# Two-layer trunk: windowed gated mixing, then causal attention with gated residuals

A Trainium2 kernel in Tile, and a series of changes to it. Each change is traced through the code, then its result is given.

The kernel handles 2048 tokens in four chunks of 512. A first phase runs sixteen dense steps per chunk and, after every second chunk, twenty-one `run_block` steps that form q, k and v from seven block products. Operands are split into a high and a low float32r half, multiplied on the Tensor engine into PSUM, evacuated by the Scalar and Vector engines and stored to DRAM tiles; a second phase reads them back for attention and the output projections. Work that must wait is queued as closures in `todo` and `lag`, and `tick()` traces those that are due. Tile supplies the semaphores; what the code controls is the order in which tiles of a tag are first written, against the few slots of that tag.

## The inputs

The reference program's inputs, by name, type and shape:

~~~text
x: float32 [1, 2048, 1024]
p: float32 [2, 1, 2048, 256]
a_norm: float32 [1, 1024]
a_w_in: float32 [1, 1024, 2048]
a_w_group: float32 [1, 4, 256, 256]
a_scale: float32 [1, 1024]
a_w_out: float32 [1, 1024, 1024]
kv_norm: float32 [1024]
w_kv: float32 [1024, 2048]
k_norm: float32 [64]
b_norm: float32 [1, 1024]
b_w_in: float32 [1, 1024, 2048]
b_q_norm: float32 [1, 64]
b_w_out: float32 [1, 1024, 1024]
ple_w: float32 [2, 256, 1024]
ple_gate_w: float32 [2, 1024, 1024]
~~~

## The kernel

This version passes the check below. Parts that the changes do not touch are left out, as marked.

~~~python
from contextlib import ExitStack
import concourse.bass as bass
import concourse.tile as tile
from concourse import mybir
from concourse._compat import with_exitstack
from concourse.masks import make_identity
F32 = mybir.dt.float32
F32R = mybir.dt.float32r
AF = mybir.ActivationFunctionType
ALU = mybir.AluOpType
AX = mybir.AxisListType
P = 128
D = 1024
S = 2048
KT = D // P
NH = 16
HD = 64
PLE = 256
W5 = 512
NSUB = S // W5
EPS = 1e-6
WIN = (2, 4, 8, 16)
HALO = 16
def f(ap):
    return ap.bitcast(F32)
@with_exitstack
def trunk_kernel(ctx, tc, x, p, a_norm, a_w_in, a_w_group, a_scale, a_w_out, kv_norm, w_kv,
                 k_norm, b_norm, b_w_in, b_q_norm, b_w_out, ple_w, ple_gate_w, out):
    nc = tc.nc
    V, A, G, T = nc.vector, nc.scalar, nc.gpsimd, nc.tensor
    cp = ctx.enter_context(tc.tile_pool(name="cp", bufs=1))
    dram = ctx.enter_context(tc.tile_pool(name="dram", bufs=1, space=bass.MemoryType.DRAM))
    ident = cp.tile([P, P], F32, name="ident")
    make_identity(nc, ident)
    ones = cp.tile([P, 1], F32, name="ones")
    V.memset(ones, 1.0)
    neghalf = cp.tile([P, 8], F32, name="neghalf")
    V.memset(neghalf, -0.5)
    rcnt = cp.tile([P, 4, HALO], F32, name="rcnt")
    for g, w in enumerate(WIN):
# ... lines 41 to 43 left out
    g_a = cp.tile([P, KT], F32, name="g_a")
    gains = cp.tile([P, 3 * KT], F32, name="gains")
    g_s, g_b, g_kv = (gains[:, i * KT : (i + 1) * KT] for i in range(3))
    gqk = cp.tile([P, 1], F32, name="gqk")
    qscale = cp.tile([P, NSUB * 4, NH], F32, name="qscale")
    r2all = cp.tile([P, NSUB, 4], F32, name="r2all")
    epsall = cp.tile([P, NSUB, 4], F32, name="epsall")
    r2s = [r2all[:, s, :] for s in range(NSUB)]
    x2d = [[dram.tile([P, W5], F32, name=f"x2d{s}_{o}") for o in range(KT)] for s in range(NSUB)]
    x2p = [[dram.tile([P, 2, W5], F32, name=f"x2p{s}_{o}") for o in range(KT)] for s in range(NSUB)]
    zd = [[dram.tile([P, W5], F32, name=f"zd{s}_{o}") for o in range(KT)] for s in range(NSUB)]
    qd = [[dram.tile([P, 2, W5], F32, name=f"qd{s}_{m}") for m in range(NH // 2)] for s in range(NSUB)]
    kd = [[dram.tile([P, 2, W5], F32, name=f"kd{s}_{m}") for m in range(NH // 2)] for s in range(NSUB)]
    vd = [[dram.tile([8, P, 4, P], F32, name=f"vd{s}_{b}") for b in range(2)] for s in range(NSUB)]
    ve = [[dram.tile([4, W5], F32, name=f"ve{s}_{b}") for b in range(2)] for s in range(NSUB)]
    wod = [dram.tile([P, 2, 2, 4, P], F32, name=f"wod{o}") for o in range(KT)]
    wgd = [dram.tile([P, 2, 2, 4, P], F32, name=f"wgd{o}") for o in range(KT)]
    wzd = [dram.tile([P, 2, 2, 4, P], F32, name=f"wzd{o}") for o in range(KT)]
    wld = [dram.tile([P, 2, 2, P], F32, name=f"wld{o}") for o in range(KT)]
    wtd = {(kind, t, k): dram.tile([P, W5], F32, name=f"wt_{kind}{t}_{k}")
           for kind in "qkv" for t in (1, 2, 3, 4) for k in range(4)}
    def rsqrt_mean(out_ap, ss, n, pool, tag):
        w = ss.shape[-1]
        ms = pool.tile([P, w], F32, tag=tag + "ms", name="ms")
        G.tensor_scalar(out=ms, in0=ss, scalar1=1.0 / n, scalar2=EPS, op0=ALU.mult, op1=ALU.add)
        G.tensor_tensor(out=out_ap, in0=ms, in1=neghalf[:, 0:w], op=ALU.pow)
        return ms
    state = {"w": 0, "first": True, "u": 0, "d": 0}
    split_once = {}
    def load_w(pools, src, kts, c0, n, gain=None, kept=None, stay=lambda ins: ins):
        wpairs = pools
        units = []
        srcr = src.rearrange("(k q) n -> q k n", q=P)
        kk = min(W5 // n, kts)
        for k0 in range(0, kts, kk):
            state["u"] += 1
            pr = wpairs[state["u"] % 2].tile([P, 2, kk, n], F32R, tag="wpair", name="wpair")
            units.append(pr)
            if (kept, c0, k0) in split_once:
                nc.sync.dma_start(out=f(pr), in_=split_once[kept, c0, k0])
                continue
            raw = io.tile([P, kk, n], F32, tag="io", name="wraw")
            (nc.scalar if state["first"] else nc.sync).dma_start(out=raw, in_=srcr[:, k0 : k0 + kk, c0 : c0 + n])
            if gain is None:
                stay(A.copy(out=pr[:, 0], in_=raw))
                state["w"] += 1
                (G if state["w"] % 3 else V).tensor_tensor(out=pr[:, 1], in0=raw, in1=f(pr[:, 0]), op=ALU.subtract)
            else:
                for j in range(kk):
                    g = gain[:, k0 + j : k0 + j + 1]
                    A.activation(out=pr[:, 0, j], in_=raw[:, j], func=AF.Identity, scale=g)
                    V.scalar_tensor_tensor(out=pr[:, 1, j], in0=raw[:, j], scalar=g, in1=f(pr[:, 0, j]),
                                           op0=ALU.mult, op1=ALU.subtract)
            if kept is not None:
                d = split_once[kept, c0, k0] = dram.tile([P, 2, kk, n], F32, name=f"{kept}_{c0}_{k0}")
                nc.sync.dma_start(out=d, in_=f(pr))
        return units
    def load_block(pools, src, base, gain, kind, block):
        wpairs = pools
        units = []
        for k in range(4):
            state["u"] += 1
            pr = wpairs[state["u"] % 2].tile([P, 2, 1, W5], F32R, tag="wpair", name="wpair")
            units.append(pr)
            raw = io.tile([P, W5], F32, tag="io", name="wraw")
            if block in (1, 2, 3, 4):
                nc.sync.dma_start(out=raw, in_=wtd[kind, block, k])
                A.copy(out=pr[:, 0, 0], in_=raw)
                state["w"] += 1
                on_pool = kind != "k" and state["w"] % 2
                (G if on_pool else V).tensor_tensor(out=pr[:, 1, 0], in0=raw, in1=f(pr[:, 0, 0]),
                                                           op=ALU.subtract)
            else:
                row, half = {"11": (0, 0), "21": (4, 0), "22": (4, 1)}[block]
                col = base + (half ^ (kind == "v")) * W5
                nc.sync.dma_start(out=raw, in_=src[(row + k) * P : (row + k + 1) * P, col : col + W5])
                g = gain[:, row + k : row + k + 1]
                A.activation(out=pr[:, 0, 0], in_=raw, func=AF.Identity, scale=g)
                V.scalar_tensor_tensor(out=pr[:, 1, 0], in0=raw, scalar=g, in1=f(pr[:, 0, 0]),
                                       op0=ALU.mult, op1=ALU.subtract)
        return units
    def wst(units, kt, hl, c0, n=P):
        kk = units[0].shape[2]
        return units[kt // kk][:, hl, kt % kk, c0 : c0 + n]
    def product(pss_, units, acts, c0s, order=None, beside=(), begin=True, end=True):
        beside = iter(beside)
        order = order or range(len(acts))
        for kt in order:
            for ps, c0 in zip(pss_, c0s):
                T.matmul(ps, wst(units, kt, 0, c0), acts[kt][:, 0], start=(begin and kt == order[0]), stop=False)
                T.matmul(ps, wst(units, kt, 0, c0), acts[kt][:, 1], start=False, stop=False)
                T.matmul(ps, wst(units, kt, 1, c0), acts[kt][:, 0], start=False,
                         stop=(end and kt == order[-1]))
            next(beside, None)
        for _ in beside:
            pass
    io = ctx.enter_context(tc.tile_pool(name="io", bufs=10))
    act = ctx.enter_context(tc.tile_pool(name="act", bufs=22))
    wboth = ctx.enter_context(tc.tile_pool(name="wboth", bufs=6))
    psboth = ctx.enter_context(tc.tile_pool(name="psboth", bufs=2, space=bass.MemoryType.PSUM))
    def pair(nm):
        return act.tile([P, 2, W5], F32R, tag="act", name=nm)
    def load_q(c, h):
        qa = io.tile([P, W5], F32R, tag="io", name="qa")
        qb = io.tile([P, W5], F32R, tag="io", name="qb")
        rows = qd[c][h // 2][h % 2 * HD : (h % 2 + 1) * HD]
        for l in range(2):
            nc.sync.dma_start(out=f(qa)[l * HD : (l + 1) * HD], in_=rows[:, l])
            nc.sync.dma_start(out=f(qb)[(1 - l) * HD : (2 - l) * HD], in_=rows[:, l])
        return qa, qb
    def load_k(kc, h):
        kk = io.tile([P, W5], F32R, tag="io", name="kk")
        rows = kd[kc][h // 2][h % 2 * HD : (h % 2 + 1) * HD]
        for l in range(2):
            nc.sync.dma_start(out=f(kk)[l * HD : (l + 1) * HD], in_=rows[:, l])
        return kk
    def load_v(kc, h):
        vv = io.tile([P, 4, P], F32R, tag="io", name="vv")
        nc.sync.dma_start(out=f(vv), in_=vd[kc][h // 8][h % 8])
        return vv
    def stored(src):
        units = []
        for u in [src[:, 0], src[:, 1]] if len(src.shape) == 5 else [src]:
            pr = wboth.tile([P, 2, u.shape[2], P], F32R, tag="wpair", name="wpair")
            nc.sync.dma_start(out=f(pr), in_=u)
            units.append(pr)
        return units
    early = {"v": [], "s": []}
    with ExitStack() as st:
        wpair = st.enter_context(tc.tile_pool(name="wpair", bufs=6))
        wp = (wpair, wboth)
        t2 = st.enter_context(tc.tile_pool(name="t2", bufs=2))
        psd = st.enter_context(tc.tile_pool(name="psd", bufs=4, space=bass.MemoryType.PSUM))
        pst = st.enter_context(tc.tile_pool(name="pst", bufs=2, space=bass.MemoryType.PSUM))
        def dense():
            state["d"] += 1
            return (psd if state["d"] % 3 else psboth).tile([P, W5], F32, tag="psd", name="psd")
        def turned():
            return pst.tile([P, 4, P], F32, tag="pst", name="pst")
        def tmp(nm):
            return t2.tile([P, W5], F32, tag="tmp", name=nm, bufs=10)
        hp = st.enter_context(tc.tile_pool(name="hp", bufs=1))
        halo = [[hp.tile([P, HALO], F32, name=f"halo{o}_{i}") for i in range(2)] for o in range(KT)]
        for o in range(KT):
            V.memset(halo[o][0], 0.0)
        def bcast(r, nm, rb=None):
            ps = turned()
            for j in range(4):
                ins = T.transpose(ps[:, j, :], r[:, j : j + 1].to_broadcast([P, P]), ident)
                if j == 0:
                    tc.keep_in_program_order(ins)
            if rb is None:
                rb = t2.tile([P, W5], F32, tag="rb", name="rb" + nm, bufs=1)
            A.copy(out=rb, in_=ps.rearrange("q j t -> q (j t)"))
            return rb
        def split(pr, src, lo):
            A.copy(out=pr[:, 0], in_=src)
            lo.tensor_tensor(out=pr[:, 1], in0=src, in1=f(pr[:, 0]), op=ALU.subtract)
        late = []
        def settle():
            while late:
                late.pop(0)()
        chunk = [{"zs": {}, "m": {}, "fold": {}} for _ in range(NSUB)]
        def load_x(s, q):
            xs = chunk[s].setdefault("xs", [])
            xs.append([])
            for jp in range(2):
                xin = io.tile([P, 2, 2 * P], F32, tag="io", name="xin")
# ... lines 212 to 217 left out
        def prep(s):
            stay = (lambda ins: ins) if s else tc.keep_in_program_order
            xs, col = chunk[s]["xs"], chunk[s].setdefault("x", [])
            parts = t2.tile([P, 4, 4], F32, tag="parts", name="parts")
            def squares(q):
                for j in range(4):
                    stay(A.activation(out=tmp("junk")[:, 0 : 2 * P], in_=xs[q][j // 2][:, j % 2, :], func=AF.Square,
                                      accum_out=parts[:, q, j : j + 1]))
            def norm():
                r = t2.tile([P, 4], F32, tag="rx", name="rx")
                s2 = t2.tile([P, 2, 4], F32, tag="s2x", name="s2x")
                ss = t2.tile([P, 4], F32, tag="ssx", name="ssx")
                V.tensor_tensor(out=s2, in0=parts[:, 0:2], in1=parts[:, 2:4], op=ALU.add)
                V.tensor_tensor(out=ss, in0=s2[:, 0], in1=s2[:, 1], op=ALU.add)
                rsqrt_mean(r, ss, D, t2, "x")
                chunk[s]["r"] = r
# ... lines 234 to 255 left out
        def load_first(g):
            srcr = a_w_in[0].rearrange("(k q) n -> q k n", q=P)
            wz0["c0"] = D + g * 256
            for q in range(4):
                load_x(0, q)
                raw = (t2.tile([P, 2, 256], F32, tag="t4", name="wraw", bufs=3) if q < 3
                       else io.tile([P, 2, 256], F32, tag="io", name="wraw"))
                (nc.sync if q else nc.scalar).dma_start(out=raw, in_=srcr[:, 2 * q : 2 * q + 2, wz0["c0"] : wz0["c0"] + 256])
                wz0["raw"].append(raw)
        def first_weights(q):
            raw = wz0["raw"][q]
            state["u"] += 1
            pr = wp[state["u"] % 2].tile([P, 2, 2, 256], F32R, tag="wpair", name="wpair")
# ... lines 269 to 275 left out
            def store():
                d = split_once["wi", wz0["c0"], 2 * q] = dram.tile([P, 2, 2, 256], F32, name=f"wz0_{q}")
                nc.sync.dma_start(out=d, in_=f(pr))
# ... lines 279 to 284 left out
            def behind():
                for kt in range(KT):
                    next(lead, None)
                    if kt == 4:
                        wg.extend(load_w(wp, a_w_group[0, 3], 2, 0, 256, stay=tc.keep_in_program_order))
                    if kt > 2:
                        next(folded, None)
                    yield
                yield from folded
# ... lines 294 to 302 left out
                def load(raw=raw, p0=p0):
                    nc.sync.dma_start(
                        out=raw.rearrange("q e (k n) -> q (e k) n", k=2),
                        in_=a_w_in[0].rearrange("(k q) n -> q k n", q=P)[:, p0 : p0 + 4, g * 256 : (g + 1) * 256])
                load()
            return raws, wg
        def fold(g, raws, wg):
            units = chunk[0].setdefault("wu", {})[g] = []
            wts = []
            def across(i):
                pt = turned()
                for ct in range(2):
                    for e in range(2):
                        T.transpose(pt[:, 2 * ct + e, :], raws[i][:, e, ct * P : (ct + 1) * P], ident)
                wt = pair("wt")
                split(wt, pt.rearrange("q j t -> q (j t)"), V)
                wts.append(wt)
            def mapped(i):
# ... lines 321 to 330 left out
                pr = wp[state["u"] % 2].tile([P, 2, 2, 256], F32R, tag="wpair", name="wpair")
# ... lines 332 to 337 left out
                d = split_once["wi", g * 256, 2 * i] = dram.tile([P, 2, 2, 256], F32, name=f"wu_{g}_{i}")
# ... lines 339 to 367 left out
        def run_u(s, g, wu):
# ... lines 369 to 371 left out
            for k in range(2):
                o = 2 * g + k
                ub = t2.tile([P, HALO + W5], F32, tag="ub", name="ub", bufs=2)
# ... lines 375 to 378 left out
                while sh < win:
                    nx = t2.tile([P, HALO + W5], F32, tag="us", name="us", bufs=2)
# ... lines 381 to 387 left out
                if s == 0:
                    t0 = t2.tile([P, HALO], F32, tag="t0", name="t0")
# ... lines 390 to 396 left out
                else:
                    split(pr, po, V)
        def whole(prs, nm, place=None):
            ts = []
            for pr in prs:
                ts.append((place or tmp)(nm))
                G.tensor_tensor(out=ts[-1], in0=f(pr[:, 0]), in1=f(pr[:, 1]), op=ALU.add)
            return ts
# ... lines 405 to 419 left out
        def residual(s, ts, pss2):
            ck = chunk[s]
            for t, ps in zip(ts, pss2):
                V.tensor_tensor(out=t, in0=ps, in1=t, op=ALU.add)
            for t in ts:
                pr = pair("x1")
                split(pr, t, V)
                ck.setdefault("x1", []).append(pr)
        def fetch_p(s):
            chunk[s]["pin"] = pin = [io.tile([P, 2, PLE], F32, tag="io", name="pin") for _ in range(2)]
            for e in range(2):
                t0 = s * W5 + e * 2 * P
                nc.sync.dma_start(out=pin[e], in_=p[0, 0, t0 : t0 + 2 * P, :].rearrange("(j q) n -> q j n", q=P))
# ... lines 433 to 442 left out
        def run_g(s, b, wg, wl):
# ... lines 444 to 448 left out
            def turning():
                for kt in range(KT):
                    if kt in (3, 6) and s % 2 == 0:
                        next(chunk[s]["nxt"], None)
                    yield
# ... lines 454 to 458 left out
            for k in range(2):
                V.tensor_tensor(out=sgs[k], in0=pls[k], in1=sgs[k], op=ALU.mult)
                V.tensor_tensor(out=ts[k], in0=sgs[k], in1=ts[k], op=ALU.add)
            for k in range(2):
                o, t = 2 * b + k, ts[k]
# ... lines 464 to 467 left out
            for k in range(2):
                o, t = 2 * b + k, ts[k]
                sq = tmp("sq")
                A.activation(out=sq, in_=t, func=AF.Square)
                if o:
                    na = t2.tile([P, W5], F32, tag="acc", name="acc")
                    G.tensor_tensor(out=na, in0=ck["acc"], in1=sq, op=ALU.add)
                    sq = na
                ck["acc"] = sq
        def norm2(s):
            ck = chunk[s]
            if "r2" not in ck:
                ps = turned()
                for j in range(4):
                    T.matmul(ps[:, 0, j : j + 1], ck["acc"][:, j * P : (j + 1) * P], ones, start=True, stop=True)
                ss = t2.tile([P, 4], F32, tag="ssx", name="ss2")
                A.copy(out=ss, in_=ps[:, 0, 0:4])
                ms = rsqrt_mean(r2s[s], ss, D, t2, "x")
                G.tensor_scalar(out=epsall[:, s, :], in0=ms, scalar1=EPS, scalar2=None, op0=ALU.mult)
                ck["r2"] = r2s[s]
        def rj(s, j):
            return chunk[s]["r2"][:, j : j + 1]
        def out_tile(kind, s, b, j):
            if kind == "v" and s == NSUB - 1 and b:
                both = f(pair("vl"))
                chunk[s].setdefault("vl", {})[j] = both[:, 1]
                return both[:, 0]
            return tmp("vr" if kind == "v" else "qs")
        nth = [0]
        couple = [{"banks": {}, "sums": {}, "next": {}} for _ in range(NSUB // 2)]
        clock, todo, lag = [0], [], []
        def later(k, fn):
            todo.append((clock[0] + k, fn))
        def tick():
            clock[0] += 1
            for item in [t for t in todo if t[0] <= clock[0]]:
                todo.remove(item)
                item[1]()
            for _ in range(2 if len(lag) > 3 and clock[0] % 2 else 1):
                if lag and lag[0][0] <= clock[0]:
                    lag.pop(0)[1]()
        def load_left(e, name, ks):
            cp_ = couple[e // 2]
            for k in ks:
                pr = pair(name)
                src = x2p[e + 1][4 + k] if name == "a22" else x2p[e][k + (4 if name == "a12" else 0)]
                nc.sync.dma_start(out=f(pr), in_=src)
                cp_.setdefault(name, []).append(pr)
        def fetch(s, o):
            t = io.tile([P, W5], F32, tag="io", name="xsum")
            nc.sync.dma_start(out=t, in_=x2d[s][o])
            return t
        def put(e, name, t, lo):
            pr = pair(name)
            split(pr, t, lo)
            couple[e // 2].setdefault(name, []).append(pr)
        def sum12(e, k):
            a21, a22, a11 = fetch(e + 1, k), fetch(e + 1, 4 + k), fetch(e, k)
            G.tensor_tensor(out=a22, in0=a21, in1=a22, op=ALU.add)
            put(e, "s1", a22, V)
            V.tensor_tensor(out=a11, in0=a22, in1=a11, op=ALU.subtract)
            put(e, "s2", a11, G)
        def sum4(e, k):
            s2, a12 = couple[e // 2]["s2"][k], fetch(e, 4 + k)
            G.tensor_tensor(out=a12, in0=a12, in1=f(s2[:, 0]), op=ALU.subtract)
            V.tensor_tensor(out=a12, in0=a12, in1=f(s2[:, 1]), op=ALU.subtract)
            put(e, "s4", a12, G)
        def sum3(e, k):
            a11, a21 = fetch(e, k), fetch(e + 1, k)
            G.tensor_tensor(out=a11, in0=a11, in1=a21, op=ALU.subtract)
            put(e, "s3", a11, V)
        def run_block(e, kind, block, ws):
# ... lines 540 to 543 left out
            for i in range(4):
# ... lines 545 to 559 left out
                elif block == 2:
                    V.tensor_tensor(out=sums[i], in0=ps, in1=sums[i], op=ALU.add)
                elif block == 1:
                    V.tensor_tensor(out=nexts[i], in0=ps, in1=sums[i], op=ALU.add)
                elif block == "21":
                    final(kind, e, first, i, ps, None)
                elif block == "22":
                    final(kind, e, second, i, ps, sums[i])
# ... lines 568 to 571 left out
                if kind != "k" and block in (3, 4) and i % 2 and "nxt" in chunk[e + 1]:
                    next(chunk[e + 1]["nxt"], None)
                tick()
        def final(kind, s, b, j, ps, more):
            t = out_tile(kind, s, b, j)
            r2 = r2s[s][:, j : j + 1]
            eps = epsall[:, s, j : j + 1]
            if kind == "v":
                if more is None:
                    A.activation(out=t, in_=ps, func=AF.Identity, scale=r2)
                else:
                    V.tensor_tensor(out=t, in0=ps, in1=more, op=ALU.add)
                    A.activation(out=t, in_=t, func=AF.Identity, scale=r2)
                later(1, lambda: values(s, b, j, t))
                return
            if more is None:
                A.copy(out=t, in_=ps)
            else:
                V.tensor_tensor(out=t, in0=ps, in1=more, op=ALU.add)
            keyed(s, kind, b, j, t, eps)
        def values(s, b, j, vr):
            last = s == NSUB - 1 and b
            queue = nc.sync if last else nc.scalar
            vrs, parts = chunk[s].setdefault(("vr", b), {}), chunk[s].setdefault(("vs", b), {})
            vr8 = vr.rearrange("q (h d) -> q h d", d=HD)
            if last:
                vs = chunk[s]["vl"][j]
            else:
                nth[0] += 1
                tag = "tmp" if nth[0] % 3 else "us"
                vs = t2.tile([P, W5], F32, tag=tag, name="vs", bufs=10 if tag == "tmp" else 2)
            vrs[j], parts[j] = vr, vs
            queue.dma_start(out=ve[s][b][j : j + 1], in_=vr[P - 1 : P])
            def rows(stay=lambda ins: ins):
                for lo, hi in ((0, 112), (112, P - 1)):
                    stay(queue.dma_start(out=vs[lo + 1 : hi + 1], in_=vr[lo:hi]))
            def first(j, stay=lambda ins: ins):
                vs = parts[j]
                if j:
                    stay(queue.dma_start(out=vs[0:1], in_=vrs[j - 1][P - 1 : P]))
                elif s:
                    stay(queue.dma_start(out=vs[0:1], in_=ve[s - 1][b][3:4]))
                else:
                    V.memset(vs[0:1], 0.0)
            if last:
                early["s"].append((j, lambda: (rows(tc.keep_in_program_order), first(j, tc.keep_in_program_order))))
                early["v"].append((j, lambda: differences(s, b, j, vr8, vs.rearrange("q (h d) -> q h d", d=HD))))
                return
            rows()
            for i in (j, j + 1):
                if i in parts and (not i or i - 1 in vrs):
                    first(i)
                    both = [a[i].rearrange("q (h d) -> q h d", d=HD) for a in (vrs, parts)]
                    later(4, lambda i=i, both=both: differences(s, b, i, *both))
        def differences(s, b, j, vr, vs):
            if s == NSUB - 1 and b:
                stay = tc.keep_in_program_order
                vv = pair("vv").rearrange("q e (g n) -> q (e g) n", n=2 * HD).rearrange("q h (e d) -> q h e d", d=HD)
            else:
                stay = lambda ins: ins
                vv = t2.tile([P, 8, 2, HD], F32R, tag="t4", name="vv", bufs=3)
            stay(G.tensor_tensor(out=vs, in0=vs, in1=vr, op=ALU.subtract))
            stay(A.copy(out=vv[:, :, 0, :], in_=vs))
            stay(V.tensor_tensor(out=vv[:, :, 1, :], in0=vs, in1=f(vv[:, :, 0, :]), op=ALU.subtract))
            stay(nc.sync.dma_start(
                out=vd[s][b][:, :, j, :].rearrange("h q n -> q h n"), in_=f(vv).rearrange("q h e d -> q h (e d)")))
        def keyed(s, kind, b, j, qs, eps):
            qs = qs.rearrange("q (h d) -> q h d", d=HD)
            sq = t2.tile([P, 8, HD], F32, tag="ub", name="sqq", bufs=2)
            A.activation(out=sq, in_=qs, func=AF.Square)
            ss = t2.tile([P, 8], F32, tag="ssq", name="ssq", bufs=14)
            V.tensor_reduce(out=ss, in_=sq, op=ALU.add, axis=AX.X)
            V.tensor_scalar(out=ss, in0=ss, scalar1=1.0 / HD, scalar2=eps, op0=ALU.mult, op1=ALU.add)
            def root(out_ap):
                G.tensor_tensor(out=out_ap, in0=ss, in1=neghalf, op=ALU.pow)
            if kind == "q":
                later(8, lambda: root(qscale[:, 4 * s + j, 8 * b : 8 * b + 8]))
                turn_heads(s, kind, b, j, qs)
                return
            rq = t2.tile([P, 8], F32, tag="rq", name="rq", bufs=10)
            root(rq)
            def normed():
                wide = rq.unsqueeze(2).to_broadcast([P, 8, HD])
                tc.keep_in_program_order(V.tensor_tensor(out=qs, in0=qs, in1=wide, op=ALU.mult))
                turn_heads(s, kind, b, j, qs)
            later(6, normed)
        def turn_heads(s, kind, b, j, rows_j):
            rows = chunk[s].setdefault((kind, b), {})
            rows[j] = rows_j
            if j % 2 == 0:
                return
            def finish(m):
                pt = turned()
                for i in range(4):
                    ins = T.transpose(
                        pt[:, i, :],
                        rows[j - 1 + i % 2][:, 2 * (m + i // 2) : 2 * (m + i // 2) + 2, :].rearrange("q h d -> q (h d)"),
                        ident)
                    if i == 0:
                        tc.keep_in_program_order(ins)
                pt = pt.rearrange("q j t -> q (j t)")
                hl = t2.tile([P, 2, W5], F32R, tag="t4", name="hl", bufs=3)
                if kind == "k":
                    split(hl, pt, V)
                else:
                    A.activation(out=hl[:, 0], in_=pt, func=AF.Identity, scale=gqk)
                    V.scalar_tensor_tensor(out=hl[:, 1], in0=pt, scalar=gqk, in1=f(hl[:, 0]),
                                           op0=ALU.mult, op1=ALU.subtract)
                dst = kd if kind == "k" else qd
                for e in range(2):
                    nc.sync.dma_start(out=dst[s][4 * b + m + e][:, :, (j - 1) * P : (j + 1) * P],
                                      in_=f(hl)[:, :, e * 2 * P : (e + 1) * 2 * P])
                if s == NSUB - 1 and not b and j == 3 and not m:
                    if kind == "q":
                        early["q"] = load_q(s, 0)
                    else:
                        early["k"] = [load_k(s, 0), load_k(s - 1, 0)]
            for m in (0, 2):
                lag.append((clock[0] + 2, lambda m=m: finish(m)))
        def turn_rows(dst, rows):
            n = rows.shape[0]
            pt = turned()
            T.transpose(pt[:, 0, :n], rows, ident[:n, :n])
            return A.copy(out=dst, in_=pt[:, 0, :n])
        def load_gains(vs, dst):
            rows = t2.tile([len(vs) * KT, P], F32, tag="grow", name="grow", bufs=1)
            for i, v in enumerate(vs):
                (nc.scalar if state["first"] else nc.sync).dma_start(
                    out=rows[i * KT : (i + 1) * KT], in_=v.rearrange("(k q) -> k q", q=P))
            return turn_rows(dst, rows)
        def load_head_gains():
            rows = t2.tile([2, P], F32, tag="hrow", name="hrow", bufs=1)
            for i, v in enumerate((k_norm, b_q_norm[0])):
                for e in range(2):
                    nc.sync.dma_start(out=rows[i : i + 1, e * HD : (e + 1) * HD], in_=v.rearrange("(o d) -> o d", o=1))
            gs = t2.tile([P, 2], F32, tag="gs", name="gs", bufs=1)
            turn_rows(gs, rows)
            V.scalar_tensor_tensor(out=gqk, in0=gs[:, 1:2], scalar=-(HD ** -0.5), in1=gs[:, 0:1],
                                   op0=ALU.mult, op1=ALU.mult)
        steps = []
        for s in range(NSUB):
            for g in (3, 2, 1, 0):
                def load(g=g, s=s, z=0):
                    if not s and z and g < 3:
                        chunk[0]["fold"][g] = load_fold(g)
                    if not s and not z:
                        return (None,)
                    return (load_w(wp, a_w_in[0], KT, z * D + g * 256, 256, g_a, "wi"),)
                steps.append((lambda load=load: load(z=1), lambda *w, s=s, g=g: run_z(s, g, *w)))
# ... lines 721 to 733 left out
                        def load(wsrc=wsrc, base=base, gain=gain, kind=kind, block=block):
                            return (load_block(wp, wsrc, base, gain, kind, block),)
                        steps.append((load, lambda *w, e=s - 1, kind=kind, block=block: run_block(e, kind, block, *w)))
        def combine(kind, src, base, gain, k):
            half = []
            for row in (k, 4 + k):
                raw = f(t2.tile([P, 2, W5], F32R, tag="t4", name="craw", bufs=3))
# ... lines 741 to 752 left out
        def keep(src, kts, k0, o, dst, gain=None):
            raw = io.tile([P, kts, P], F32, tag="io", name="kraw")
            nc.sync.dma_start(out=raw, in_=src.rearrange("(k q) n -> q k n", q=P)[:, k0 : k0 + kts, o * P : (o + 1) * P])
            pr = t2.tile([P, 2, kts, P], F32R, tag="t4", name="kpair", bufs=3)
            if gain is None:
                split(pr, raw, G)
            else:
                for j in range(kts):
                    g = gain[:, k0 + j : k0 + j + 1]
                    A.activation(out=pr[:, 0, j], in_=raw[:, j], func=AF.Identity, scale=g)
                    V.scalar_tensor_tensor(out=pr[:, 1, j], in0=raw[:, j], scalar=g, in1=f(pr[:, 0, j]),
                                           op0=ALU.mult, op1=ALU.subtract)
            nc.sync.dma_start(out=dst, in_=f(pr))
        kept = []
# ... lines 767 to 775 left out
        aside = {}
        for i, combo in enumerate(combos):
            aside[i // 6, (8, 9, 10, 12, 13, 14)[i % 6]] = [combo]
        places = [(s, i) for s in (2, 3) for i in (8, 9, 9, 10, 10, 11, 11, 12, 13, 14)]
        for s in (1, 3):
            places += [(s, 16 + i) for i in range(1, 13) for _ in range(2 - i % 2)]
        for place, fn in zip(places, kept):
            aside.setdefault(place, []).append(fn)
        assert len(places) == len(kept)
        turned_gain = load_gains([a_norm[0]], g_a)
        load_first(3)
        chunk[0]["fold"][3] = load_fold(3)
        tc.keep_in_program_order(turned_gain)
        state["first"] = False
        ready = [(None,)]
        place = [(s, n) for s in range(NSUB) for n in range(37 if s % 2 else 16)]
        for i, (_, run) in enumerate(steps):
            s, step = place[i]
            n = step - 16
            if step == 10:
                fetch_p(s)
            if n in (1, 2, 3, 4):
# ... lines 798 to 806 left out
            if n == 15:
                load_left(s - 1, "a22", range(4))
            if s % 2 and step in (13, 14):
                load_left(s - 1, "a11", (2 * step - 26, 2 * step - 25))
            if s % 2 and step in (15, 16):
                load_left(s - 1, "a12", (2 * step - 30, 2 * step - 29))
            if s == NSUB - 1 and n in (18, 19, 20):
                for o in (2 * n - 36, 2 * n - 35):
                    pr = pair("xz")
                    nc.sync.dma_start(out=f(pr), in_=x2p[s][o])
                    chunk[s].setdefault("xz", []).append(pr)
            if s % 2:
                quarter = n - 14
            else:
                quarter = step - 11
            if s + 1 < NSUB and 0 <= quarter < 4:
                load_x(s + 1, quarter)
                if "nxt" not in chunk[s]:
                    chunk[s]["nxt"] = prep(s + 1)
            ahead_of = 3 if step >= 14 and s % 2 else 2
            while len(ready) < ahead_of and i + len(ready) < len(steps):
                ready.append(steps[i + len(ready)][0]())
            if i + 1 == len(steps):
                early["w"] = stored(wzd[0])
            run(*ready.pop(0))
            for _ in range(4 if n < 0 else 0):
                tick()
            if not i:
                load_gains([a_scale[0], b_norm[0], kv_norm], gains)
                load_head_gains()
            if n == 8 or s % 2 and not step:
                norm2(s - (not step))
            for fn in aside.pop((s, step), []):
                fn()
        assert not aside
        while todo or lag:
            tick()
        early["v"] = [fn for _, fn in sorted(early["v"], key=lambda a: a[0])]
        early["s"] = [fn for _, fn in sorted(early["s"], key=lambda a: a[0])]
        settle()
    with ExitStack() as st:
        kap = st.enter_context(tc.tile_pool(name="kap", bufs=1))
        ppool = st.enter_context(tc.tile_pool(name="ppool", bufs=12))
        t2 = st.enter_context(tc.tile_pool(name="s2", bufs=2))
        psa = st.enter_context(tc.tile_pool(name="psa", bufs=2, space=bass.MemoryType.PSUM))
        pso = st.enter_context(tc.tile_pool(name="pso", bufs=2, space=bass.MemoryType.PSUM))
        psl = st.enter_context(tc.tile_pool(name="psl", bufs=2, space=bass.MemoryType.PSUM))
        NK = 4
        kaps = [kap.tile([P, W5], F32, name=f"kap{i}") for i in range(NK)]
        zeros = kap.tile([P, 1], F32, name="zeros")
        V.memset(zeros, 0.0)
        ahead = kap.tile([P, W5], F32, name="ahead")
# ... lines 859 to 863 left out
        def soon(k, fn):
            if tail[0]:
                fn()
                return lambda: None
            item = (now[0] + k, len(due), fn)
            due.append(item)
            def force():
                if item in due:
                    due.remove(item)
                    fn()
            return force
        def settle(n=None):
            while due and (n is None or min(due, key=lambda d: d[0])[0] <= n):
                item = min(due, key=lambda d: d[0])
                due.remove(item)
                item[2]()
        def stay(ins):
            return ins if tail[0] else tc.keep_in_program_order(ins)
        def load_ends(c):
            raw = t2.tile([8, W5], F32, tag="tmp", name="ends", bufs=4)
            for b in range(2):
                nc.sync.dma_start(out=raw[4 * b : 4 * b + 4], in_=ve[c][b])
            def turned():
                pt = psa.tile([P, 4, 8], F32, tag="psa", name="psae")
                for m in range(4):
                    T.transpose(pt[:, m, :], raw[:, m * P : (m + 1) * P], ident[0:8, 0:8])
                en = t2.tile([P, NH // 2, 4], F32, tag="en", name="en")
                A.copy(out=en.rearrange("q (b m) j -> q m b j", b=2), in_=pt.rearrange("q m (b j) -> q m b j", b=2))
                ends[c] = en
            return turned
        def front(st, j):
            w = (j + 1) * P if st["diag"] else W5
            r0 = W5 - w
            ps = psl.tile([P, W5], F32, tag="psl", name="psl")
# ... lines 898 to 904 left out
            def scan():
                pp = ppool.tile([P, W5], F32, tag="pp", name="pp")
# ... lines 907 to 915 left out
        def turn(st, kt):
            j0 = kt if st["diag"] else 0
            pt = psa.tile([P, W5], F32, tag="psa", name="psa")
# ... lines 919 to 926 left out
        def gather(st, kt):
            cs = slice((kt if st["diag"] else 0) * P, W5)
            if st["diag"] and kt == 0:
                st["o"].append(pso.tile([P, W5], F32, tag="pso", name="pso"))
# ... lines 931 to 933 left out
            if st["last"] and kt == 3:
                half, os, c, h2 = st["h"] % 2, st["os"], st["c"], st["h"] // 2
                mine, other = slice(half * HD, (half + 1) * HD), slice((1 - half) * HD, (2 - half) * HD)
                def gated():
                    zt = t2.tile([P, W5], F32, tag="zt", name="zt", bufs=1)
                    nc.sync.dma_start(out=zt, in_=zd[c][h2])
                    for j in range(4):
                        js = slice(j * P, (j + 1) * P)
                        stay(A.activation(out=os[:, js], in_=os[:, js], func=AF.Identity,
                                          bias=ends[c][:, h2, j : j + 1]))
                    G.tensor_tensor(out=os, in0=os, in1=zt, op=ALU.mult)
# ... lines 945 to 949 left out
        def dense():
            if tail[0] and tail[0] % 4:
                tail[0] += 1
                return psl.tile([P, W5], F32, tag="psl", name="psdt")
            if tail[0]:
                tail[0] += 1
            return psboth.tile([P, W5], F32, tag="psd", name="psd")
        def piecewise(ps, units, acts, c0):
            n = len(acts)
            for kt in range(n):
                T.matmul(ps, wst(units, kt, 0, c0), acts[kt][:, 0], start=(kt == 0), stop=False)
                yield
                T.matmul(ps, wst(units, kt, 0, c0), acts[kt][:, 1], start=False, stop=False)
                yield
                T.matmul(ps, wst(units, kt, 1, c0), acts[kt][:, 0], start=False, stop=(kt == n - 1))
                yield
        def pair_up(c):
            if len(ogs[c]) < len(outs[c]):
                os = outs[c][len(ogs[c])]
                pr = pair("og")
                stay(A.copy(out=pr[:, 0], in_=os))
                soon(1, lambda: V.tensor_tensor(out=pr[:, 1], in0=os, in1=f(pr[:, 0]), op=ALU.subtract))
                ogs[c].append(pr)
        def gate_z(c):
# ... lines 974 to 978 left out
            ps = (psl if "w" in early else psa).tile([P, 4, P], F32, tag="psl" if "w" in early else "psa", name="psar")
            for j in range(4):
                T.transpose(ps[:, j, :], r2s[c][:, j : j + 1].to_broadcast([P, P]), ident)
            rb = kap.tile([P, W5], F32, tag="rb", name="rb")
            A.copy(out=rb, in_=ps.rearrange("q j t -> q (j t)"))
            for o in range(KT):
# ... lines 985 to 987 left out
                zr = t2.tile([P, W5], F32, tag="tmp", name="zr", bufs=4)
                V.tensor_tensor(out=zr, in0=ps, in1=rb, op=ALU.mult)
                def silu(o=o, zr=zr):
                    sg = t2.tile([P, W5], F32, tag="tmp", name="sgz", bufs=4)
                    stay(A.activation(out=sg, in_=zr, func=AF.Sigmoid))
                    G.tensor_tensor(out=zr, in0=zr, in1=sg, op=ALU.mult)
                    nc.sync.dma_start(out=zd[c][o], in_=zr)
# ... lines 995 to 997 left out
        POSTZ = 8 * 24
        POST = 8 * 24 + 8 * 31 + 2
        def post(c):
            pin = t2.tile([P, 4, PLE], F32, tag="pin", name="pin", bufs=1)
# ... lines 1002 to 1006 left out
            for o in range(KT):
                wo = stored(wod[o])
                xr = t2.tile([P, W5], F32, tag="tmp", name="xr", bufs=4)
# ... lines 1010 to 1014 left out
                def halves(pr=pr, xr=xr):
                    stay(A.copy(out=pr[:, 0], in_=xr))
                    G.tensor_tensor(out=pr[:, 1], in0=xr, in1=f(pr[:, 0]), op=ALU.subtract)
# ... lines 1018 to 1020 left out
            for k in range(2):
                pt = psa.tile([P, W5], F32, tag="psa", name="psap")
# ... lines 1023 to 1031 left out
            for o in range(KT):
# ... lines 1033 to 1036 left out
                sg = t2.tile([P, W5], F32, tag="tmp", name="sg", bufs=4)
# ... lines 1038 to 1044 left out
                def finish(o=o, sg=sg, summed=summed):
                    summed()
                    pt = psa.tile([P, 4, P], F32, tag="psa", name="psao")
                    for j in range(4):
                        T.transpose(pt[:, j, :], sg[:, j * P : (j + 1) * P], ident)
                    ot = t2.tile([P, 4, P], F32, tag="ot", name="ot", bufs=1)
# ... lines 1051 to 1062 left out
        def beside(c):
            if c < NSUB - 1:
                yield from post(c + 1)
                return
            for cz in range(c, -1, -1):
                yield from gate_z(cz)
# ... lines 1069 to 1076 left out
        LAG_T, LAG_G = 6, 8
        AHEAD = 4
# ... lines 1079 to 1081 left out
        def begin(i):
            c, h, kc = slots[i]
            if kc == c:
                if h == 1:
                    early["ends"] = load_ends(c)
                os = head["os"] if h % 2 else t2.tile([P, W5], F32, tag="os", name="os", bufs=9)
# ... lines 1088 to 1138 left out
_INS = ['x', 'p', 'a_norm', 'a_w_in', 'a_w_group', 'a_scale', 'a_w_out', 'kv_norm', 'w_kv', 'k_norm',
        'b_norm', 'b_w_in', 'b_q_norm', 'b_w_out', 'ple_w', 'ple_gate_w']
_OUTS = [((1, 2048, 1024), 'float32')]
def kernel(**inputs):
# ... lines 1143 to 1149 left out
    for name in _INS:
        a = _np.ascontiguousarray(inputs[name])
        arrays[f"in_{name}_dram"] = a
        args.append(nc.dram_tensor(f"in_{name}_dram", a.shape, _mybir.dt.from_np(a.dtype), kind="ExternalInput").ap())
    for i, (shape, dtype) in enumerate(_OUTS):
        dt = _mybir.dt.from_np(_np.dtype(dtype))
        args.append(nc.dram_tensor(f"out_{i}_dram", shape, dt, kind="ExternalOutput").ap())
# ... lines 1157 to 1162 left out
~~~

## The check

Each version is built for the chip and then run in the instruction-level simulator with its race detector on. The run must end, and the outputs must be finite and agree with the reference within bounds. A version can fail by a data race (a PSUM bank conflict among them), a semaphore race, a deadlock, NaN or inf, wrong values, a read of memory that it has not written, or a refusal by the build. The simulator fills memory that was never written with NaN and refuses most reads of bytes that still belong to an earlier tile. Tile gives a tile its slot at its first write; tiles of one tag take their slots in the order in which the code first writes them, while other ready work may be reordered; a deadlock over slots is found when the kernel is built.

## Change 1, to the kernel above

~~~diff
--- before.py
+++ after.py
@@ -816,7 +816,7 @@
                     nc.sync.dma_start(out=f(pr), in_=x2p[s][o])
                     chunk[s].setdefault("xz", []).append(pr)
             if s % 2:
-                quarter = n - 14
+                quarter = n - 15
             else:
                 quarter = step - 11
             if s + 1 < NSUB and 0 <= quarter < 4:
@@ -827,14 +827,14 @@
             while len(ready) < ahead_of and i + len(ready) < len(steps):
                 ready.append(steps[i + len(ready)][0]())
             if i + 1 == len(steps):
+                early["q"] = load_q(NSUB - 1, 0)
+                lag.append((clock[0], lambda: early.update(k=[load_k(NSUB - 1, 0), load_k(NSUB - 2, 0)])))
                 early["w"] = stored(wzd[0])
             run(*ready.pop(0))
-            for _ in range(4 if n < 0 else 0):
-                tick()
             if not i:
                 load_gains([a_scale[0], b_norm[0], kv_norm], gains)
                 load_head_gains()
-            if n == 8 or s % 2 and not step:
+            if n == 1 or s % 2 and not step:
                 norm2(s - (not step))
             for fn in aside.pop((s, step), []):
                 fn()
~~~

The change moves odd-chunk `load_x` one step later and `norm2` to `n == 1`, drops the four `tick()` calls per dense step, and adds `load_q`/`load_k` at the last step. Two things are to be checked: whether every `tmp` tile awaited in `todo` or `lag` has its readers traced before its slot's next tile, and whether the added loads follow their `qd` and `kd` writes.

`values` is traced one tick after `final`, and `differences` four ticks after that. `run_block` ticks once per row. Without the dense loop's calls, nothing ticks from chunk 1's last block until chunk 3's first. The four v rows that close chunk 1 therefore leave all four `differences` in `todo`. Their `nth` counts are consecutive, one is a multiple of 3, and so one `vs` sits in `us`, which has two slots.

Chunk 2's `run_u` asks for `us` in `while sh < win:`. The second `nx` finds one slot held by the first `nx` and the other by `vs`. `run_u` stops, the PSUM banks of the steps behind it stay full, later matmuls stop, the twelve `wpair` slots stay held and `wraw` tiles fill `io`. The later `kraw` loads of chunk 2 queue behind them, their `kpair` tiles wait in `t4`, and the `vv` of `differences` stands behind those. Only the reads that fill `vv` free `vs`, so the circle is closed.

The added `load_q` and `load_k` stand in chunk 3's last step, behind this circle.

Verdict: it deadlocks.

Result: the version deadlocked.

~~~text
DeadlockException: Deadlock detected!
Tile ub_7403 (needed by I-7404, InstTensorCopy from kernel.py::375) is waiting for a slot of tag 'ub' (without tag= or offset=, a tile's tag is its name) of pool 't2' (bufs=2); all of that tag's slots are held by ub_7241, ub_7257.
Tile us_7247 (needed by I-7248, InstTensorTensor from kernel.py::382) is waiting for a slot of tag 'us' (without tag= or offset=, a tile's tag is its name) of pool 't2' (bufs=2); all of that tag's slots are held by us_7245, vs_7062.
Tile wraw_7836 (needed by I-7837, InstDMACopy from kernel.py::86) is waiting for a slot of tag 'io' of pool 'io' (bufs=10); all of that tag's slots are held by wraw_7658, wraw_7663, wraw_7668, wraw_7673, wraw_7752, wraw_7757, wraw_7762, wraw_7767, wraw_7826, wraw_7831.
[cut]
~~~

## Change 2, to the kernel above

~~~diff
--- before.py
+++ after.py
@@ -47,7 +47,6 @@
     gqk = cp.tile([P, 1], F32, name="gqk")
     qscale = cp.tile([P, NSUB * 4, NH], F32, name="qscale")
     r2all = cp.tile([P, NSUB, 4], F32, name="r2all")
-    epsall = cp.tile([P, NSUB, 4], F32, name="epsall")
     r2s = [r2all[:, s, :] for s in range(NSUB)]
     x2d = [[dram.tile([P, W5], F32, name=f"x2d{s}_{o}") for o in range(KT)] for s in range(NSUB)]
     x2p = [[dram.tile([P, 2, W5], F32, name=f"x2p{s}_{o}") for o in range(KT)] for s in range(NSUB)]
@@ -67,7 +66,6 @@
         ms = pool.tile([P, w], F32, tag=tag + "ms", name="ms")
         G.tensor_scalar(out=ms, in0=ss, scalar1=1.0 / n, scalar2=EPS, op0=ALU.mult, op1=ALU.add)
         G.tensor_tensor(out=out_ap, in0=ms, in1=neghalf[:, 0:w], op=ALU.pow)
-        return ms
     state = {"w": 0, "first": True, "u": 0, "d": 0}
     split_once = {}
     def load_w(pools, src, kts, c0, n, gain=None, kept=None, stay=lambda ins: ins):
@@ -110,8 +108,7 @@
                 nc.sync.dma_start(out=raw, in_=wtd[kind, block, k])
                 A.copy(out=pr[:, 0, 0], in_=raw)
                 state["w"] += 1
-                on_pool = kind != "k" and state["w"] % 2
-                (G if on_pool else V).tensor_tensor(out=pr[:, 1, 0], in0=raw, in1=f(pr[:, 0, 0]),
+                (G if state["w"] % 2 else V).tensor_tensor(out=pr[:, 1, 0], in0=raw, in1=f(pr[:, 0, 0]),
                                                            op=ALU.subtract)
             else:
                 row, half = {"11": (0, 0), "21": (4, 0), "22": (4, 1)}[block]
@@ -482,8 +479,7 @@
                     T.matmul(ps[:, 0, j : j + 1], ck["acc"][:, j * P : (j + 1) * P], ones, start=True, stop=True)
                 ss = t2.tile([P, 4], F32, tag="ssx", name="ss2")
                 A.copy(out=ss, in_=ps[:, 0, 0:4])
-                ms = rsqrt_mean(r2s[s], ss, D, t2, "x")
-                G.tensor_scalar(out=epsall[:, s, :], in0=ms, scalar1=EPS, scalar2=None, op0=ALU.mult)
+                rsqrt_mean(r2s[s], ss, D, t2, "x")
                 ck["r2"] = r2s[s]
         def rj(s, j):
             return chunk[s]["r2"][:, j : j + 1]
@@ -503,9 +499,8 @@
             for item in [t for t in todo if t[0] <= clock[0]]:
                 todo.remove(item)
                 item[1]()
-            for _ in range(2 if len(lag) > 3 and clock[0] % 2 else 1):
-                if lag and lag[0][0] <= clock[0]:
-                    lag.pop(0)[1]()
+            if lag and lag[0][0] <= clock[0]:
+                lag.pop(0)[1]()
         def load_left(e, name, ks):
             cp_ = couple[e // 2]
             for k in ks:
@@ -575,7 +570,6 @@
         def final(kind, s, b, j, ps, more):
             t = out_tile(kind, s, b, j)
             r2 = r2s[s][:, j : j + 1]
-            eps = epsall[:, s, j : j + 1]
             if kind == "v":
                 if more is None:
                     A.activation(out=t, in_=ps, func=AF.Identity, scale=r2)
@@ -588,7 +582,7 @@
                 A.copy(out=t, in_=ps)
             else:
                 V.tensor_tensor(out=t, in0=ps, in1=more, op=ALU.add)
-            keyed(s, kind, b, j, t, eps)
+            keyed(s, kind, b, j, t, r2)
         def values(s, b, j, vr):
             last = s == NSUB - 1 and b
             queue = nc.sync if last else nc.scalar
@@ -635,21 +629,20 @@
             stay(V.tensor_tensor(out=vv[:, :, 1, :], in0=vs, in1=f(vv[:, :, 0, :]), op=ALU.subtract))
             stay(nc.sync.dma_start(
                 out=vd[s][b][:, :, j, :].rearrange("h q n -> q h n"), in_=f(vv).rearrange("q h e d -> q h (e d)")))
-        def keyed(s, kind, b, j, qs, eps):
+        def keyed(s, kind, b, j, qs, scale):
             qs = qs.rearrange("q (h d) -> q h d", d=HD)
             sq = t2.tile([P, 8, HD], F32, tag="ub", name="sqq", bufs=2)
-            A.activation(out=sq, in_=qs, func=AF.Square)
-            ss = t2.tile([P, 8], F32, tag="ssq", name="ssq", bufs=14)
+            A.activation(out=sq, in_=qs, func=AF.Square, scale=scale)
+            ss = t2.tile([P, 8], F32, tag="ssq", name="ssq", bufs=8)
             V.tensor_reduce(out=ss, in_=sq, op=ALU.add, axis=AX.X)
-            V.tensor_scalar(out=ss, in0=ss, scalar1=1.0 / HD, scalar2=eps, op0=ALU.mult, op1=ALU.add)
-            def root(out_ap):
-                G.tensor_tensor(out=out_ap, in0=ss, in1=neghalf, op=ALU.pow)
+            rq = t2.tile([P, 8], F32, tag="rq", name="rq", bufs=10)
+            rsqrt_mean(rq, ss, HD, t2, "q")
             if kind == "q":
-                later(8, lambda: root(qscale[:, 4 * s + j, 8 * b : 8 * b + 8]))
+                G.tensor_scalar(out=qscale[:, 4 * s + j, 8 * b : 8 * b + 8], in0=rq, scalar1=scale, scalar2=-1.0,
+                                op0=ALU.mult, op1=ALU.mult)
                 turn_heads(s, kind, b, j, qs)
                 return
-            rq = t2.tile([P, 8], F32, tag="rq", name="rq", bufs=10)
-            root(rq)
+            G.tensor_scalar(out=rq, in0=rq, scalar1=scale, scalar2=None, op0=ALU.mult)
             def normed():
                 wide = rq.unsqueeze(2).to_broadcast([P, 8, HD])
                 tc.keep_in_program_order(V.tensor_tensor(out=qs, in0=qs, in1=wide, op=ALU.mult))
@@ -776,9 +769,8 @@
         aside = {}
         for i, combo in enumerate(combos):
             aside[i // 6, (8, 9, 10, 12, 13, 14)[i % 6]] = [combo]
-        places = [(s, i) for s in (2, 3) for i in (8, 9, 9, 10, 10, 11, 11, 12, 13, 14)]
-        for s in (1, 3):
-            places += [(s, 16 + i) for i in range(1, 13) for _ in range(2 - i % 2)]
+        places = [(1, 16 + i) for i in range(1, 21)] + [(s, i) for s in (2, 3) for i in (8, 9, 9, 10, 10, 11, 11, 12, 13, 14)]
+        places += [(3, 16 + i) for i in range(1, 17)]
         for place, fn in zip(places, kept):
             aside.setdefault(place, []).append(fn)
         assert len(places) == len(kept)
@@ -816,7 +808,7 @@
                     nc.sync.dma_start(out=f(pr), in_=x2p[s][o])
                     chunk[s].setdefault("xz", []).append(pr)
             if s % 2:
-                quarter = n - 14
+                quarter = n - 15
             else:
                 quarter = step - 11
             if s + 1 < NSUB and 0 <= quarter < 4:
~~~

The change drops `epsall`, has `keyed` square scaled rows and rescale the root by `r2`, with a factor -1.0 in `qscale`, and retimes `lag`, `places` and `load_x`. Two things are to be checked: whether `lag` at one entry per tick lets held `tmp` tiles free for later ones, and whether `qscale` times `gqk` carries the sign that the scores need.

`turn_heads` appends two entries to `lag` for every two rows, and `run_block` calls `tick()` after every row, so over the blocks one entry per tick drains what the rows add. Its `finish` asks for a `pst` bank and a `t4` slot, never for `tmp`. The dense steps still tick four times each. Held rows do get their readers.

For the second place, let m be the mean square of an unscaled row. `Square` with `scale=scale` gives r2²·m, `rsqrt_mean` gives (r2²·m + EPS)^-0.5, and the multiplication by `r2` gives (m + EPS/r2²)^-0.5. Since `r2` is the root of `ms` to the power -1, EPS/r2² is the EPS·`ms` that `epsall` held, so the magnitude is kept.

The sign is not. `qscale` now carries `scalar2=-1.0`, while `gqk` still has `scalar=-(HD ** -0.5)`. Before the change `qscale` was a positive power and the product held one minus; now it holds two. Every attention score reaches the unchanged second phase negated, and the output is wrong.

Verdict: it gives wrong values.

Result: the version gave wrong values.

~~~text
output 0 (1, 2048, 1024): relative error 9.686e-01 (under 2e-2 is asked for); farthest at (0, 1962, 785): -60.73988723754883 for 44.06880187988281
~~~

## Change 3, to the kernel above

~~~diff
--- before.py
+++ after.py
@@ -47,7 +47,6 @@
     gqk = cp.tile([P, 1], F32, name="gqk")
     qscale = cp.tile([P, NSUB * 4, NH], F32, name="qscale")
     r2all = cp.tile([P, NSUB, 4], F32, name="r2all")
-    epsall = cp.tile([P, NSUB, 4], F32, name="epsall")
     r2s = [r2all[:, s, :] for s in range(NSUB)]
     x2d = [[dram.tile([P, W5], F32, name=f"x2d{s}_{o}") for o in range(KT)] for s in range(NSUB)]
     x2p = [[dram.tile([P, 2, W5], F32, name=f"x2p{s}_{o}") for o in range(KT)] for s in range(NSUB)]
@@ -67,7 +66,6 @@
         ms = pool.tile([P, w], F32, tag=tag + "ms", name="ms")
         G.tensor_scalar(out=ms, in0=ss, scalar1=1.0 / n, scalar2=EPS, op0=ALU.mult, op1=ALU.add)
         G.tensor_tensor(out=out_ap, in0=ms, in1=neghalf[:, 0:w], op=ALU.pow)
-        return ms
     state = {"w": 0, "first": True, "u": 0, "d": 0}
     split_once = {}
     def load_w(pools, src, kts, c0, n, gain=None, kept=None, stay=lambda ins: ins):
@@ -110,8 +108,7 @@
                 nc.sync.dma_start(out=raw, in_=wtd[kind, block, k])
                 A.copy(out=pr[:, 0, 0], in_=raw)
                 state["w"] += 1
-                on_pool = kind != "k" and state["w"] % 2
-                (G if on_pool else V).tensor_tensor(out=pr[:, 1, 0], in0=raw, in1=f(pr[:, 0, 0]),
+                (G if state["w"] % 2 else V).tensor_tensor(out=pr[:, 1, 0], in0=raw, in1=f(pr[:, 0, 0]),
                                                            op=ALU.subtract)
             else:
                 row, half = {"11": (0, 0), "21": (4, 0), "22": (4, 1)}[block]
@@ -482,8 +479,7 @@
                     T.matmul(ps[:, 0, j : j + 1], ck["acc"][:, j * P : (j + 1) * P], ones, start=True, stop=True)
                 ss = t2.tile([P, 4], F32, tag="ssx", name="ss2")
                 A.copy(out=ss, in_=ps[:, 0, 0:4])
-                ms = rsqrt_mean(r2s[s], ss, D, t2, "x")
-                G.tensor_scalar(out=epsall[:, s, :], in0=ms, scalar1=EPS, scalar2=None, op0=ALU.mult)
+                rsqrt_mean(r2s[s], ss, D, t2, "x")
                 ck["r2"] = r2s[s]
         def rj(s, j):
             return chunk[s]["r2"][:, j : j + 1]
@@ -503,9 +499,8 @@
             for item in [t for t in todo if t[0] <= clock[0]]:
                 todo.remove(item)
                 item[1]()
-            for _ in range(2 if len(lag) > 3 and clock[0] % 2 else 1):
-                if lag and lag[0][0] <= clock[0]:
-                    lag.pop(0)[1]()
+            if lag and lag[0][0] <= clock[0]:
+                lag.pop(0)[1]()
         def load_left(e, name, ks):
             cp_ = couple[e // 2]
             for k in ks:
@@ -575,7 +570,6 @@
         def final(kind, s, b, j, ps, more):
             t = out_tile(kind, s, b, j)
             r2 = r2s[s][:, j : j + 1]
-            eps = epsall[:, s, j : j + 1]
             if kind == "v":
                 if more is None:
                     A.activation(out=t, in_=ps, func=AF.Identity, scale=r2)
@@ -588,7 +582,7 @@
                 A.copy(out=t, in_=ps)
             else:
                 V.tensor_tensor(out=t, in0=ps, in1=more, op=ALU.add)
-            keyed(s, kind, b, j, t, eps)
+            keyed(s, kind, b, j, t, r2)
         def values(s, b, j, vr):
             last = s == NSUB - 1 and b
             queue = nc.sync if last else nc.scalar
@@ -635,21 +629,20 @@
             stay(V.tensor_tensor(out=vv[:, :, 1, :], in0=vs, in1=f(vv[:, :, 0, :]), op=ALU.subtract))
             stay(nc.sync.dma_start(
                 out=vd[s][b][:, :, j, :].rearrange("h q n -> q h n"), in_=f(vv).rearrange("q h e d -> q h (e d)")))
-        def keyed(s, kind, b, j, qs, eps):
+        def keyed(s, kind, b, j, qs, scale):
             qs = qs.rearrange("q (h d) -> q h d", d=HD)
             sq = t2.tile([P, 8, HD], F32, tag="ub", name="sqq", bufs=2)
-            A.activation(out=sq, in_=qs, func=AF.Square)
-            ss = t2.tile([P, 8], F32, tag="ssq", name="ssq", bufs=14)
+            A.activation(out=sq, in_=qs, func=AF.Square, scale=scale)
+            ss = t2.tile([P, 8], F32, tag="ssq", name="ssq", bufs=8)
             V.tensor_reduce(out=ss, in_=sq, op=ALU.add, axis=AX.X)
-            V.tensor_scalar(out=ss, in0=ss, scalar1=1.0 / HD, scalar2=eps, op0=ALU.mult, op1=ALU.add)
-            def root(out_ap):
-                G.tensor_tensor(out=out_ap, in0=ss, in1=neghalf, op=ALU.pow)
+            rq = t2.tile([P, 8], F32, tag="rq", name="rq", bufs=10)
+            rsqrt_mean(rq, ss, HD, t2, "q")
             if kind == "q":
-                later(8, lambda: root(qscale[:, 4 * s + j, 8 * b : 8 * b + 8]))
+                G.tensor_scalar(out=qscale[:, 4 * s + j, 8 * b : 8 * b + 8], in0=rq, scalar1=scale, scalar2=-1.0,
+                                op0=ALU.mult, op1=ALU.mult)
                 turn_heads(s, kind, b, j, qs)
                 return
-            rq = t2.tile([P, 8], F32, tag="rq", name="rq", bufs=10)
-            root(rq)
+            G.tensor_scalar(out=rq, in0=rq, scalar1=scale, scalar2=None, op0=ALU.mult)
             def normed():
                 wide = rq.unsqueeze(2).to_broadcast([P, 8, HD])
                 tc.keep_in_program_order(V.tensor_tensor(out=qs, in0=qs, in1=wide, op=ALU.mult))
@@ -706,7 +699,7 @@
                     nc.sync.dma_start(out=rows[i : i + 1, e * HD : (e + 1) * HD], in_=v.rearrange("(o d) -> o d", o=1))
             gs = t2.tile([P, 2], F32, tag="gs", name="gs", bufs=1)
             turn_rows(gs, rows)
-            V.scalar_tensor_tensor(out=gqk, in0=gs[:, 1:2], scalar=-(HD ** -0.5), in1=gs[:, 0:1],
+            V.scalar_tensor_tensor(out=gqk, in0=gs[:, 1:2], scalar=HD ** -0.5, in1=gs[:, 0:1],
                                    op0=ALU.mult, op1=ALU.mult)
         steps = []
         for s in range(NSUB):
@@ -776,9 +769,8 @@
         aside = {}
         for i, combo in enumerate(combos):
             aside[i // 6, (8, 9, 10, 12, 13, 14)[i % 6]] = [combo]
-        places = [(s, i) for s in (2, 3) for i in (8, 9, 9, 10, 10, 11, 11, 12, 13, 14)]
-        for s in (1, 3):
-            places += [(s, 16 + i) for i in range(1, 13) for _ in range(2 - i % 2)]
+        places = [(1, 16 + i) for i in range(1, 21)] + [(s, i) for s in (2, 3) for i in (8, 9, 9, 10, 10, 11, 11, 12, 13, 14)]
+        places += [(3, 16 + i) for i in range(1, 17)]
         for place, fn in zip(places, kept):
             aside.setdefault(place, []).append(fn)
         assert len(places) == len(kept)
@@ -816,7 +808,7 @@
                     nc.sync.dma_start(out=f(pr), in_=x2p[s][o])
                     chunk[s].setdefault("xz", []).append(pr)
             if s % 2:
-                quarter = n - 14
+                quarter = n - 15
             else:
                 quarter = step - 11
             if s + 1 < NSUB and 0 <= quarter < 4:
~~~

The change drops `epsall`, computes norms in `keyed` from rows scaled by `r2`, moves the minus sign from `gqk` to `qscale`, and retimes `lag`, `places` and `load_x`. Two things are to be checked: whether `qscale` times `gqk` keeps its value and sign, and whether `lag` at one entry per tick frees each `tmp` tile before its slot is needed.

`gqk` now takes `scalar=HD ** -0.5` and `qscale` takes `scalar2=-1.0`; before, the minus stood in `gqk` alone. The product keeps exactly one. For its size, let m be the unscaled mean square: `rsqrt_mean` yields (r2²·m + EPS)^-0.5, and times `r2` this is (m + EPS/r2²)^-0.5. As `r2` is `ms` to the power -0.5, EPS/r2² equals the EPS·`ms` of `epsall`. The k path multiplies by `scale` without a sign and never reads `gqk`. Value and sign hold.

Two q or k rows add two entries to `lag`, each row ends in one `tick()`, and each tick takes one due entry. `finish` needs `pst` and `t4`, never `tmp`. A k row waits six ticks for `normed`, so at most seven rows stand before its pair's multiplies; a v row may take two slots, but one `vs` in three goes to `us`. These rows likely find their `tmp` slots. After the last block, step 0 is `run_z` followed by four ticks, which is the delay of the closing v rows' `differences`.

`places` still counts 20 + 20 + 16 = 56, and `load_x` falls on `n` 15 to 18, inside 0 to 20.

Verdict: it passes the check.

Result: the version passed the check.

## Change 4, on top of change 3

~~~diff
--- before.py
+++ after.py
@@ -488,7 +488,11 @@
                 both = f(pair("vl"))
                 chunk[s].setdefault("vl", {})[j] = both[:, 1]
                 return both[:, 0]
-            return tmp("vr" if kind == "v" else "qs")
+            return cell("vr" if kind == "v" else "qs")
+        def cell(nm):
+            nth[0] += 1
+            tag = ("tmp", "tmp", "ub", "tmp", "tmp", "us", "tmp")[nth[0] % 7]
+            return t2.tile([P, W5], F32, tag=tag, name=nm, bufs=10 if tag == "tmp" else 2)
         nth = [0]
         couple = [{"banks": {}, "sums": {}, "next": {}} for _ in range(NSUB // 2)]
         clock, todo, lag = [0], [], []
@@ -616,7 +620,9 @@
                 if i in parts and (not i or i - 1 in vrs):
                     first(i)
                     both = [a[i].rearrange("q (h d) -> q h d", d=HD) for a in (vrs, parts)]
-                    later(4, lambda i=i, both=both: differences(s, b, i, *both))
+                    late.append(lambda i=i, both=both: differences(s, b, i, *both))
+            while len(late) > 2:
+                late.pop(0)()
         def differences(s, b, j, vr, vs):
             if s == NSUB - 1 and b:
                 stay = tc.keep_in_program_order
@@ -631,7 +637,7 @@
                 out=vd[s][b][:, :, j, :].rearrange("h q n -> q h n"), in_=f(vv).rearrange("q h e d -> q h (e d)")))
         def keyed(s, kind, b, j, qs, scale):
             qs = qs.rearrange("q (h d) -> q h d", d=HD)
-            sq = t2.tile([P, 8, HD], F32, tag="ub", name="sqq", bufs=2)
+            sq = cell("sqq").rearrange("q (h d) -> q h d", d=HD)
             A.activation(out=sq, in_=qs, func=AF.Square, scale=scale)
             ss = t2.tile([P, 8], F32, tag="ssq", name="ssq", bufs=8)
             V.tensor_reduce(out=ss, in_=sq, op=ALU.add, axis=AX.X)
@@ -821,8 +827,6 @@
             if i + 1 == len(steps):
                 early["w"] = stored(wzd[0])
             run(*ready.pop(0))
-            for _ in range(4 if n < 0 else 0):
-                tick()
             if not i:
                 load_gains([a_scale[0], b_norm[0], kv_norm], gains)
                 load_head_gains()
~~~

The change spreads `vr`, `qs` and `sqq` over tags `tmp`, `ub` and `us` through `cell`, queues `differences` in `late`, and drops the dense-step ticks. Two things are to be checked: whether tiles held by `todo`, `lag` or `late` have their readers traced before dense steps need those slots, and whether two slots each suffice for `ub` and `us` within `run_block`.

`late` is popped in `values` only above two entries and emptied by `settle()`, in every `run_z` and after the last step; `tick()` never touches it. Two v rows therefore stay in it after chunk 1's last v block, until the `settle()` of chunk 2's first `run_z`, which is traced before `run_u` needs both slots of `us`. Chunk 1's blocks are traced first, and they stop.

There, each k or q row calls `cell` twice, for `qs` and `sqq`, and one call in seven gets `us`. A `qs` in `us` is thus followed by the `sqq` of the third row after it. Where it is a k row's and the next rows follow tick by tick, its `normed` is traced six ticks later and kept in program order, behind the reduce of that `sqq`, so this slot likely cannot come free for `sqq`.

The other slot holds the `vs` of the last v row, whose `differences` waits in `late` for the next v block. Its `vv` takes `t4` behind the `hl` tiles of k rows traced earlier, and those need a `normed` behind the same reduce. Both slots wait on the tile that asks for one: a deadlock.

Verdict: it deadlocks.

Result: the version deadlocked.

~~~text
DeadlockException: Deadlock detected!
Tile sqq_6539 (needed by I-6540, InstActivation from kernel.py::641) is waiting for a slot of tag 'us' of pool 't2' (bufs=2); all of that tag's slots are held by qs_6423, vs_6184.
Tile pst_6887 (needed by I-6888, InstMatmult from kernel.py::665) is waiting for a slot of tag 'pst' (without tag= or offset=, a tile's tag is its name) of pool 'pst' (bufs=2); all of that tag's slots are held by pst_6782, pst_6831.
Tile psd_6977 (needed by I-6978, InstMatmult from kernel.py::549) is waiting for a slot of tag 'psd' (without tag= or offset=, a tile's tag is its name) of pool 'psboth' (bufs=2); all of that tag's slots are held by psd_6524, psd_6861.
[cut]
~~~
